# A change to a kernel

A Trainium2 kernel in raw Bass. Each change is traced through the code before it is run; then its result is given, and at the end why.

## The inputs

From the reference program:

~~~python
D_MODEL = 1024
BATCH = 1
SEQ = 512
DEPTH = 1
DEC_BATCH = 8
DEC_SEQ = 8
PAST_LEN = 4096
PAGE_SIZE = 128
N_META = 16
D_RNN = D_MODEL
RG_BLOCKS = 16
RG_BS = D_RNN // RG_BLOCKS
CONV_W = 4
RG_C = 8.0
GLA_HEADS = 4
GLA_DK = D_MODEL // 2 // GLA_HEADS
GLA_DV = D_MODEL // GLA_HEADS
GLA_RANK = 16
GLA_TAU = 16.0
GLA_CHUNK = 16
PEER_HEADS = 8
PEER_NKEYS = 128
PEER_EXPERTS = PEER_NKEYS * PEER_NKEYS
PEER_TOPK = 16
PEER_DQ = 256
PEER_BLOCK = 256
EPS = 1e-6
IN_SIZES = (D_RNN, D_RNN, GLA_HEADS * GLA_DK, GLA_HEADS * GLA_DK, GLA_HEADS * GLA_DV, GLA_HEADS * GLA_DV, GLA_RANK, D_MODEL, D_MODEL)
D_IN = D_RNN * 2 + GLA_HEADS * GLA_DK * 2 + GLA_HEADS * GLA_DV * 2 + GLA_RANK + D_MODEL * 2
kernel_name = 'hawk_gla_peer_hybrid_step'
F32 = jnp.float32
_drawn_inputs = setup_inputs
def setup_inputs(seed: int = 0) -> dict:
    key = jax.random.key(seed)
    ks = jax.random.split(key, 32)
    nrm = lambda i, shape, s: jax.random.normal(ks[i], shape, F32) * s
    u_lam = jax.random.uniform(ks[12], (DEPTH, D_RNN), F32, 0.9, 0.999)
    return {
        'x_prompt': nrm(0, (BATCH, SEQ, D_MODEL), 1.0),
        'x_sample': nrm(1, (DEC_BATCH, DEC_SEQ, D_MODEL), 1.0),
        'state_conv': nrm(2, (DEPTH, DEC_BATCH, CONV_W - 1, D_RNN), 1.0),
        'state_rglru': nrm(3, (DEPTH, DEC_BATCH, D_RNN), 0.5),
        'state_gla': nrm(4, (DEPTH, DEC_BATCH, GLA_HEADS, GLA_DK, GLA_DV), 0.3),
        'meta': nrm(5, (N_META, D_MODEL), 1.0),
        'norm1_g': 1.0 + nrm(6, (DEPTH, D_MODEL), 0.02),
        'w_in': nrm(7, (DEPTH, D_MODEL, D_IN), D_MODEL ** -0.5),
        'conv_w': nrm(8, (DEPTH, CONV_W, D_RNN), CONV_W ** -0.5),
        'conv_b': nrm(9, (DEPTH, D_RNN), 0.02),
        'rg_wa': nrm(10, (DEPTH, RG_BLOCKS, RG_BS, RG_BS), RG_BS ** -0.5),
        'rg_ba': nrm(11, (DEPTH, D_RNN), 0.02),
        'rg_wx': nrm(13, (DEPTH, RG_BLOCKS, RG_BS, RG_BS), RG_BS ** -0.5),
        'rg_bx': nrm(14, (DEPTH, D_RNN), 0.02),
        'rg_lam': jnp.log(u_lam) - jnp.log1p(-u_lam),
        'gla_wg': nrm(15, (DEPTH, GLA_RANK, GLA_HEADS * GLA_DK), GLA_RANK ** -0.5),
        'gla_bg': nrm(16, (DEPTH, GLA_HEADS * GLA_DK), 0.5),
        'gla_norm_g': 1.0 + nrm(17, (DEPTH, GLA_DV), 0.02),
        'w_pa': nrm(18, (DEPTH, D_RNN, D_MODEL), D_RNN ** -0.5),
        'w_pb': nrm(19, (DEPTH, GLA_HEADS * GLA_DV, D_MODEL), (GLA_HEADS * GLA_DV) ** -0.5),
        'w_out': nrm(20, (DEPTH, D_MODEL, D_MODEL), D_MODEL ** -0.5),
        'norm2_g': 1.0 + nrm(21, (DEPTH, D_MODEL), 0.02),
        'peer_wq': nrm(22, (DEPTH, D_MODEL, PEER_HEADS * PEER_DQ), D_MODEL ** -0.5),
        'peer_k1': nrm(23, (DEPTH, PEER_HEADS, PEER_NKEYS, PEER_DQ // 2), (PEER_DQ // 2) ** -0.5),
        'peer_k2': nrm(24, (DEPTH, PEER_HEADS, PEER_NKEYS, PEER_DQ // 2), (PEER_DQ // 2) ** -0.5),
        'peer_u': nrm(25, (DEPTH, PEER_EXPERTS, D_MODEL), D_MODEL ** -0.5),
        'peer_v': nrm(26, (DEPTH, PEER_EXPERTS, D_MODEL), PEER_HEADS ** -0.5),
        'normf_g': 1.0 + nrm(27, (D_MODEL,), 0.02),
    }
def setup_inputs(seed=0):
    import zlib
    import numpy as np
    out = dict(_drawn_inputs(seed))
    spreads = {}
    factors = {'rg_ba': 8.0, 'rg_bx': 7.768, 'gla_norm_g': 3.06, 'normf_g': 9.625, 'norm2_g': 2.903}
    for name, (base, spread) in spreads.items():
        noise = np.random.default_rng([zlib.crc32(name.encode()), seed]).standard_normal(out[name].shape)
        drawn = base * np.exp(spread * noise) if base else spread * noise
        out[name] = __import__('jax').numpy.asarray(drawn.astype(out[name].dtype))
    for name, factor in factors.items():
        out[name] = (out[name] * factor).astype(out[name].dtype)
    return out
~~~

## The kernel

This version passes the check below. Parts that the changes do not touch are left out, as marked.

~~~python
import numpy as np
import concourse.bass as bass
from concourse import mybir
from concourse.bass import ds
F32 = mybir.dt.float32
F32R = mybir.dt.float32r
U8 = mybir.dt.uint8
U32 = mybir.dt.uint32
ALU = mybir.AluOpType
ACT = mybir.ActivationFunctionType
AX = mybir.AxisListType.X
P = 128
D = 1024
KT = D // P
META, SEQ = 16, 512
NSEQ, DEC = 8, 8
TP = META + SEQ
T = TP + NSEQ * DEC
H2 = T // 2
TO = T - META
HO = TO // 2
OLAST = TO % P
EPS = 1e-6
HEADS, DK, DV, RANK = 4, 128, 256, 16
CT = (T + P - 1) // P
LAST = T - (CT - 1) * P
PREST = TP - (CT - 1) * P
# ... lines 28 to 30 left out
NGB = TO // GB
QT = 4
BQ = GB // QT
# ... lines 34 to 37 left out
N_Q, N_K, N_V, N_XA, N_ZA, N_R, N_GZ, N_PA, N_PB, N_OUT, N_WQ, N_U, N_D, N_END = (
# ... lines 39 to 42 left out
assert NGB == 2 * LOOP2 and TAIL == 4 and LOOP1 % 4 == 0
CONSTS = 16 * 8
def level_span(lv):
    hs = HALF[lv - 1]
    return (CT - 1) * P if hs > DEC else TP if hs == DEC else T
def level_tiles(lv):
    last = LAST if lv == 0 else level_span(lv) - (CT - 1) * P
# ... lines 50 to 60 left out
def build(nc, xT, trunk, up, down, cols, masks, ident, reset, segmask, iota, wgl, wg, gates, keys, conv0, h0,
          gla0, a_dram, g_dram, s_dram, yT, conv_out, h_out, gla_p, gla_s):
    def sem(name):
        return nc.semaphore(name).__enter__()
    base = 16512
    TB = KT * T * 4
    def at(name, shape, dt, off):
        return nc.alloc_sbuf_tensor_at(name, shape, dt, offset=base + off)
# ... lines 69 to 74 left out
    small = at("small", [P, 64], F32, o_const + 512)
# ... lines 76 to 78 left out
    rstd = at("rstd", [P, T], F32, o_const + 2560)
    o_x = o_const + 2560 + 2368
    x = at("x", [P, KT, T], F32, o_x)
    o_h = o_x + TB
    h_hi = at("h_hi", [P, KT, T], F32R, o_h)
    h_lo = at("h_lo", [P, KT, T], F32R, o_h + TB)
    r3 = o_h + 2 * TB
    r4 = r3 + TB
    r5 = r4 + CT * D * 4
    r6 = r5 + TB
    XPW = 3 + TP + NSEQ * (3 + DEC)
    r7 = r6 + KT * XPW * 4 + 32
    hn_raw = at("hn_raw", [P, KT, T], F32, r3)
    qk = at("qk", [P, KT, T], F32, r3)
    y_hi = at("y_hi", [P, KT, TO], F32R, r3)
    v_nat = at("v_nat", [P, CT, D], F32, r4)
    y_lo = at("y_lo", [P, KT, TO], F32R, r4)
    vT = at("vT", [P, KT, T], F32, r5)
    zed = [at(f"zed{i}", [P, HEADS, T], F32, r5 + i * TB // 2) for i in range(2)]
    o = at("o", [P, KT, T], F32, r5)
    hn2_raw = at("hn2_raw", [P, KT, T], F32, r6)
    xpad = at("xpad", [P, KT, XPW], F32, r6)
    g7 = r7
    attn = at("attn", [P, CT, HEADS, P], F32, g7)
# ... lines 103 to 109 stand in the diff
    k_seg = at("k_seg", [P, HEADS * DK], F32, g7 + 35072)
    end_cum = at("end_cum", [P, HEADS, 16], F32, g7 + 37120)
    segm = at("segm", [P, NSEQ], F32, o_const + 768)
    assert base + g7 + 37408 < 229368, g7
    wgl_sb = at("wgl_sb", [P, KT, RANK], F32, g7 + 19712)
    wg_sb = at("wg_sb", [RANK, HEADS * DK], F32, g7 + 20224)
    glT = at("glT", [RANK, T], F32, g7 + 22272)
    rst = at("rst", [P, T], F32, g7 + 24640)
# ... lines 118 to 142 stand in the diff
    scores = at("scores", [P, CT, 16, NK], F32, s3)
    oh2 = [at(f"oh2{i}", [P, QT, NK], F32R, s3 + 2048 * i) for i in range(RING)]
    oh1 = [at(f"oh1{i}", [P, QT, 2, NK], F32R, s3 + 8192 + 4096 * i) for i in range(RING)]
    row1 = [at(f"row1{i}", [P, QT, NK], F32, s3 + 45568 + 2048 * i) for i in range(RING)]
    gst = [at(f"gst{i}", [P, NK, GB], F32, s3 + 24576 + 8192 * i) for i in range(2)]
    g_hi = at("g_hi", [P, TO], F32R, s3 + 40960)
    g_lo = at("g_lo", [P, TO], F32, s3 + 40960 + 2304)
    s4 = s3 + 49152
    keys_sb = at("keys_sb", [P, PH, 2, NK], F32, s4)
    qh = [at(f"qh{i}", [P, 2, TO], F32, s4 + 8192 + 4736 * i) for i in range(2)]
    work = at("work", [P, 16, NK], F32, s4)
    cand = at("cand", [P, PH, TOPK, TOPK], F32, s4 + 8192)
    pick = at("pick", [P, PH, TOPK, TOPK], F32, s4 + 16384)
    ast = [at(f"ast{i}", [P, TO], F32, s4 + 24576 + 2368 * i) for i in range(4)]
    s5 = s4 + 24576 + 4 * 2368
    chosen = at("chosen", [P, CT, 3, P], F32, s5)
    chT = at("chT", [P, 3, TO], F32, s5 + 7680)
# ... lines 160 to 168 left out
    assert base + s6 + 6304 < 229368
    CB = E1G * TO * 4
    c_off = [o_h, o_h + CB] + [s3 + i * CB for i in range(5)] + [s5 + 7680 + 3 * TO * 4]
    place = ((7, 0), (5, 1), (3, 2), (4, 6))
    c_act, c_gate, c_hi, c_lo = (
        [at(f"{name}{i}", shape, dt, c_off[where[i]]) for i in range(2)] for name, shape, dt, where in (
            ("c_act", [P, E1G, TO], F32, place[0]), ("c_gate", [P, NGB, E1G, GB], F32, place[1]),
            ("c_hi", [P, E1G, TO], F32R, place[2]), ("c_lo", [P, E1G, TO], F32R, place[3])))
    assert 3 * CB >= 53760 and s3 + 4 * CB <= s4 + 24576 and s3 + 5 * CB <= c_off[7] and base + c_off[7] + CB < 229368
    assert base + o_h + 8 * TB + 2368 < 229368
    yraw = at("yraw", [P, KT, TO], F32, o_h)
    ps = nc.alloc_psum_tensor("ps", [P, 8, 512], F32)
    def pair(p):
        return ps[:, 2 * p:2 * p + 2, 0:H2]
    def opair(p):
        return ps[:, 2 * p:2 * p + 2, 0:HO]
    def halves(ap):
        return ap.rearrange("p (a b) -> p a b", a=2)
    def block(buf, m):
        return buf[:, ds(m, 1), :].rearrange("p o (a b) -> p (o a) b", a=2)
    def f(ap):
        return ap.bitcast(F32)
# ... lines 191 to 196 stand in the diff
    x_in = [sem(f"x_in{i}") for i in range(4)]
    sig_stored, zsa_in, sr_in, zsb_in = (sem(n) for n in ("sig_stored", "zsa_in", "sr_in", "zsb_in"))
    const_in = sem("const_in")
    rgw_in = sem("rgw_in")
    keys_in = sem("keys_in")
    raw_in = [sem(f"raw_in{i}") for i in range(4)]
    w_hi_done = sem("w_hi_done")
    w_split = sem("w_split")
    tile_done = sem("tile_done")
    pair_free = [sem(f"pair_free{i}") for i in range(2)]
    ones_set = sem("ones_set")
    masks_in = sem("masks_in")
    passed = sem("passed")
    sq_done, sq_used, ms_done, rms_done, nrm_done, hi_done, lo_done = (
        sem(n) for n in ("sq_done", "sq_used", "ms_done", "rms_done", "nrm_done", "hi_done", "lo_done"))
    dve_step, act_step = sem("dve_step"), sem("act_step")
    gl_done, gl_copied, z_done, z_read, lsig, cum_done = (
        sem(n) for n in ("gl_done", "gl_copied", "z_done", "z_read", "lsig", "cum_done"))
    vt_done, vt_copied = sem("vt_done"), sem("vt_copied")
    diff_done, exp_done, zed_done, zed_used, a_done, a_copied = (
        sem(n) for n in ("diff_done", "exp_done", "zed_done", "zed_used", "a_done", "a_copied"))
# ... lines 218 to 225 stand in the diff
        sem(n) for n in ("tap0", "conv_done", "gates_done", "ri_done", "ae_done", "w2_done", "sq2_done", "ya_done",
                         "yhi_done", "ylo_done"))
    states_done, mix_done, small_out = sem("states_done"), sem("mix_done"), sem("small_out")
    lam_abs, lam_exp = sem("lam_abs"), sem("lam_exp")
    sc_done, sc_copied = sem("sc_done"), sem("sc_copied")
    top_step, picked, gate_exp, chosen_done, ct_done, bank_read = (
        sem(n) for n in ("top_step", "picked", "gate_exp", "chosen_done", "ct_done", "bank_read"))
    a_stored = [sem(f"a_stored{i}") for i in range(4)]
    gparts_done, oh_done, ohg_done, g_mm, g_part, g_first = (
        sem(n) for n in ("gparts_done", "oh_done", "ohg_done", "g_mm", "g_part", "g_first"))
    g_stored = [sem(f"g_stored{i}") for i in range(2)]
    c_in = [sem(f"c_in{i}") for i in range(2)]
    c_raw, c_hi_done, c_lo_done = sem("c_raw"), sem("c_hi_done"), sem("c_lo_done")
    d_free = [sem(f"d_free{i}") for i in range(4)]
    y_done, y_out = sem("y_done"), sem("y_out")
    blk = nc.Block()
    with blk as b:
# ... lines 243 to 269 left out
        def _(pool):
            def split(j, n, free=True):
# ... lines 272 to 274 left out
                pool.sem_inc(passed, 1)
                nc.gpsimd.tensor_scalar(w_hi[j % 2][:, :, :], w_raw[j][:, :, :], 1.0, 1.0, ALU.mult, ALU.mult
# ... lines 277 to 286 left out
        def _(pe):
            def product(j, n, hi, lo, p, ready=None, every=False):
# ... lines 289 to 291 left out
                t0 = hi.shape[2] - 2 * w
                for k in range(KT):
                    if ready:
                        ready(k)
                    for part, (wt, act) in enumerate(((w_hi[s], hi), (w_hi[s], lo), (w_lo[s], hi))):
                        for a in range(2):
                            last = nc.tensor.matmul(
                                ps[:, 2 * p + a, 0:w], wt[:, k, :], act[:, k, t0 + a * w:t0 + (a + 1) * w],
# ... lines 300 to 306 left out
            def norm(r):
                pe.wait_ge(sq_used, KT * (r + 1))
                w = H2 if r == 0 else HO
                for a in range(2):
                    last = nc.tensor.matmul(ps[:, 4 + a, 0:w], ones[:, :], rstd[:, T - (2 - a) * w:T - (1 - a) * w],
# ... lines 312 to 315 left out
            def tile(n, act=(h_hi, h_lo)):
                pe.wait_ge(pair_free[n % 2], n // 2 + 1)
                product(n, n, *act, n % 2)
# ... lines 319 to 324 left out
            for a in range(2):
                for k in range(KT):
                    last = nc.tensor.matmul(ps[0:RANK, 4 + a, 0:H2], wgl_sb[:, k, :],
# ... lines 328 to 330 left out
            for h in range(HEADS):
                if h >= 2:
                    pe.wait_ge(z_read, 2 * (h - 1))
                for a in range(2):
                    last = nc.tensor.matmul(ps[:, 4 + 2 * (h % 2) + a, 0:H2], wg_sb[:, h * DK:(h + 1) * DK],
# ... lines 336 to 340 left out
            pe.wait_ge(z_read, 2 * HEADS)
            for c in range(CT):
                w = P if c < CT - 1 else LAST
                if c >= 2:
                    pe.wait_ge(vt_copied, c - 1)
                for m in range(KT):
                    last = nc.tensor.transpose(ps[0:w, 4 + 2 * (c % 2) + m // 4, (m % 4) * P:(m % 4 + 1) * P],
# ... lines 348 to 351 left out
            turn = 0
            for lv in range(8):
                tile(N_ZA + lv)
                if lv:
                    pe.wait_ge(zed_done, lv)
                for c, w in level_tiles(lv):
                    if turn >= 4:
                        pe.wait_ge(a_copied, turn - 3)
                    for h in range(HEADS):
                        z, zk = (qk, HEADS + h) if lv == 0 else (zed[lv % 2], h)
                        last = nc.tensor.matmul(ps[0:w, 4 + turn % 4, h * P:h * P + w], z[:, zk, c * P:c * P + w],
# ... lines 363 to 368 stand in the diff
                w, np_ = (P, P) if c < CT - 1 else (LAST, PREST)
                if c:
                    pe.wait_ge(s_done, 2 * c)
                for h in range(HEADS):
# ... lines 373 to 379 stand in the diff
                    h, d = g // 2, g % 2
                    b0 = 4 + g // 4
                    c0 = (g % 4) * P
                    last = nc.tensor.matmul(ps[:, b0, c0:c0 + w], v_nat[0:w, c, g * P:(g + 1) * P],
                                            attn[0:w, c, h, 0:w], start=True, stop=c == 0)
                    if c:
                        last = nc.tensor.matmul(ps[:, b0, c0:c0 + np_], st_p[:, h, d * P:(d + 1) * P],
                                                qk[:, h, c * P:c * P + np_], start=False, stop=True)
                last.then_inc(o_done, 1)
                pe.wait_ge(k_nat_done, c + 1)
                for hp in range(2):
                    for h in (2 * hp, 2 * hp + 1):
                        last = nc.tensor.matmul(ps[:, 7 - hp, (h % 2) * DV:(h % 2 + 1) * DV],
                                                k_nat[0:np_, h * DK:(h + 1) * DK],
                                                v_nat[0:np_, c, h * DV:(h + 1) * DV], start=True, stop=True)
# ... lines 395 to 408 stand in the diff
                pe.wait_ge(s_done, 2 * (CT + s))
                for hp in range(2):
                    for h in (2 * hp, 2 * hp + 1):
                        last = nc.tensor.matmul(ps[:, 7 - hp, (h % 2) * DV:(h % 2 + 1) * DV],
                                                k_seg[0:LAST, h * DK:(h + 1) * DK],
                                                v_nat[0:LAST, CT - 1, h * DV:(h + 1) * DV], start=True, stop=True)
                    last.then_inc(u_done, 1)
            pe.wait_ge(s_done, 2 * (CT + NSEQ))
            pe.wait_ge(o_norm, 1)
            pe.wait_ge(rgw_in, 16 * 3)
            for k in range(KT):
# ... lines 420 to 422 left out
                for g in range(2):
                    for a in range(2):
                        last = nc.tensor.matmul(ps[:, 4 + 2 * g + a, 0:H2], gate_w[:, g, k, :],
                                                xc[:, a * H2:(a + 1) * H2], start=True, stop=True)
# ... lines 427 to 430 left out
            for m in range(KT):
# ... lines 432 to 434 left out
                if m < HEADS:
# ... lines 436 to 438 left out
                    for d in range(2):
                        pe.wait_ge(osq_done, 2 * h + d + 1)
                        for a in range(2):
                            last = nc.tensor.matmul(ps[:, 4 + 2 * (h % 2) + a, 0:HO], ones[:, :],
# ... lines 443 to 449 left out
            with pe.Fori(0, PH // 2) as i:
                for j in range(4):
# ... lines 452 to 459 left out
                    for c in range(CT):
                        w = P if c < CT - 1 else OLAST
                        for side in range(2):
                            last = nc.tensor.matmul(
                                ps[0:w, 4 + c // 2, ((c % 2) * 2 + side) * P:((c % 2) * 2 + side + 1) * P],
# ... lines 465 to 471 left out
            for c in range(CT):
# ... lines 473 to 475 left out
                for q in range(3):
                    last = nc.tensor.transpose(ps[:, 4 + c % 4, q * P:q * P + w], chosen[0:w, c, q, :],
                                               idt[0:w, 0:w])
                last.then_inc(ct_done, 1)
            def gate_quad(q, n):
# ... lines 481 to 483 left out
                for t in range(QT):
                    last = nc.tensor.matmul(ps[:, 4 + 2 * (q % 2) + t // 2, (t % 2) * 2 * P:(t % 2 + 1) * 2 * P],
# ... lines 486 to 509 left out
        def _(act):
# ... lines 511 to 514 left out
            loads = ((col[:, :], cols), (idt[:, :], ident), (iot[:, :], iota), (lmask_in[:, :, :], masks),
                     (rst[:, :], reset), (segm[:, :], segmask), (wgl_sb[:, :, :], wgl), (wg_sb[:, :], wg))
            assert CONSTS == 16 * len(loads)
            for dst, src in loads:
                act.dma_start(dst, src).then_inc(const_in, 16)
            for p in range(2):
                act.sem_inc(pair_free[p], 1)
            for j in range(4):
                act.sem_inc(a_stored[j], 16)
            for j in range(2):
                act.sem_inc(g_stored[j], 16)
            epsc = small[:, 40:41]
            def norm(r, raw, split=True):
                t0 = META if r else 0
                for k in range(KT):
                    if r == 0:
                        act.wait_ge(x_in[k // 2], 16)
                    elif r == 1:
# ... lines 533 to 537 left out
                    A(sq[:, t0:], x[:, k, t0:], ACT.Square).then_inc(sq_done, 1)
                act.wait_ge(ms_done, r + 1)
                A(halves(rstd[:, t0:]), opair(2) if r else pair(2), ACT.Sqrt, bias=epsc, scale=1.0 / D
                  ).then_inc(rms_done, 1)
                if split:
                    for k in range(KT):
                        act.wait_ge(nrm_done, 8 * r + k + 1)
                        A(h_hi[:, k, t0:], raw[:, k, t0:], ACT.Copy).then_inc(hi_done, 1)
# ... lines 546 to 548 left out
            A(small[:, 16:24], small[:, 16:24], ACT.Exp, scale=-1.0).then_inc(lam_exp, 1)
            act.wait_ge(const_in, CONSTS)
            for h in range(HEADS):
# ... lines 552 to 554 left out
            act.wait_ge(z_read, 2 * HEADS)
            step(A(gtmp[:, :, :], gtmp[:, :, :], ACT.Exp, scale=-1.0), 1)
            A(gtmp[:, :, :], gtmp[:, :, :], ACT.Ln, bias=1.0).then_inc(lsig, 1)
            for n in range(8):
# ... lines 559 to 561 left out
                A(halves(qk[:, n, :]), pair(n % 2), ACT.Copy, scale=DK ** -0.5 if n < 4 else 1.0
# ... lines 563 to 568 left out
            def xa_tile(m):
                p = m % 2
                act.wait_ge(tile_done, N_XA + m + 1)
                A(xpad[:, m, 3:3 + H2], ps[:, 2 * p, 0:H2], ACT.Copy)
                A(xpad[:, m, 3 + H2:3 + TP], ps[:, 2 * p + 1, 0:TP - H2], ACT.Copy)
                A(xpad[:, m, 3 + TP:].rearrange("p (s c) -> p s c", s=NSEQ)[:, :, 3:],
                  ps[:, 2 * p + 1, TP - H2:H2].rearrange("p (s c) -> p s c", s=NSEQ), ACT.Copy
# ... lines 576 to 586 left out
            def to_dram(n, slot, func):
                act.wait_ge(tile_done, n + 1)
                if slot:
                    act.wait_ge(sig_stored, 16 * slot)
                A(halves(stg[:, :]), opair(n % 2), func).then_inc(pair_free[n % 2], 1)
                act.wait_ge(pair_free[n % 2], n // 2 + 2)
                act.dma_start(s_dram[slot, :, :], stg[:, :]).then_inc(sig_stored, 16)
            for m in range(KT):
                to_dram(N_ZA + m, m, ACT.Sigmoid)
                if 3 <= m + 2 <= 7:
                    level_exp(m + 2)
            act.wait_ge(a_done, TURNS)
            act.wait_ge(zed_done, 8)
# ... lines 600 to 645 stand in the diff
                    act.wait_ge(w2_done, 1 + 3 * k)
                A(halves(rr[:, :]), pair(2), ACT.Sigmoid, bias=c_("ba", k)).then_inc(ri_done, 1)
                A(halves(ii[:, :]), pair(3), ACT.Sigmoid, bias=c_("bx", k)).then_inc(ri_done, 1)
                act.wait_ge(ri_done, 2 * k + 2)
                A(aa[:, :], rr[:, :], ACT.Exp, scale=small[:, k:k + 1]).then_inc(ae_done, 1)
                A(rr[:, :], rr[:, :], ACT.Tanh, scale=small[:, 8 + k:9 + k]).then_inc(ae_done, 1)
                act.wait_ge(w2_done, 1 + 3 * k + 1)
                A(rr[:, :], rr[:, :], ACT.Sqrt).then_inc(sq2_done, 1)
                if k < KT - 1:
# ... lines 655 to 660 stand in the diff
                to_dram(n + 1, 2 * KT + k, ACT.Sigmoid)
            act.wait_ge(sig_stored, 16 * 3 * KT)
            def from_dram(dst, first, done):
                act.dma_start(dst[:, :, :], s_dram[first:first + KT, :, :].rearrange("k p t -> p k t")
                              ).then_inc(done, 16)
            act.wait_ge(tile_done, N_PA)
            from_dram(zsa, 0, zsa_in)
            act.wait_ge(ylo_done, KT)
            from_dram(sr, KT, sr_in)
            act.wait_ge(states_done, 1)
            act.dma_start(conv_out, cfin[:, :, :, :]).then_inc(small_out, 16)
            act.dma_start(h_out, hfin[:, :, :]).then_inc(small_out, 16)
            for h in range(HEADS):
# ... lines 674 to 678 left out
                if h:
                    act.wait_ge(o_norm, 1 + 2 * h)
                A(halves(rstd[:, META:]), opair(2 + h % 2), ACT.Sqrt, bias=epsc, scale=1.0 / DV).then_inc(orms_done, 1)
# ... lines 682 to 716 left out
            for c in range(CT):
                act.wait_ge(ct_done, c + 1)
                w = P if c < CT - 1 else OLAST
                A(chT[:, :, c * P:c * P + w], ps[:, 4 + c % 4, 0:3 * P].rearrange("p (q t) -> p q t", q=3)[:, :, 0:w],
# ... lines 721 to 751 left out
            act.sem_inc(c_in[0], 16)
# ... lines 753 to 786 left out
        def _(dve):
            V = nc.vector
            n_step = [0]
            def link(ins):
                n_step[0] += 1
                ins.then_inc(dve_step, 1)
                dve.wait_ge(dve_step, n_step[0])
            V.memset(small[:, 40:41], EPS)
            V.memset(ones[:, :], 1.0).then_inc(ones_set, 1)
            def squares(r, k):
                t0 = META if r else 0
                dve.wait_ge(sq_done, KT * r + k + 1)
                if k == 0:
                    V.tensor_copy(rstd[:, t0:], sq[:, t0:]).then_inc(sq_used, 1)
                    return
                dve.wait_ge(sq_used, KT * r + k)
                V.tensor_tensor(rstd[:, t0:], rstd[:, t0:], sq[:, t0:], ALU.add).then_inc(sq_used, 1)
            def norm(r, raw, g, split=True):
                dve.wait_ge(rms_done, r + 1)
                t0 = META if r else 0
                link(V.reciprocal(rstd[:, t0:], rstd[:, t0:]))
                for k in range(KT):
                    V.scalar_tensor_tensor(raw[:, k, t0 if split else 0:], x[:, k, t0:], c_(g, k), rstd[:, t0:],
                                           ALU.mult, ALU.mult
# ... lines 811 to 815 left out
            def lo(r, raw, k):
                dve.wait_ge(hi_done, 8 * r + k + 1)
                t0 = META if r else 0
                V.tensor_tensor(h_lo[:, k, t0:], raw[:, k, t0:], f(h_hi[:, k, t0:]), ALU.subtract
# ... lines 820 to 825 left out
            V.scalar_tensor_tensor(small[:, 16:24], lam, -1.0, lam, ALU.mult, ALU.max).then_inc(lam_abs, 1)
            norm(0, hn_raw, "norm1")
            dve.wait_ge(gl_done, 1)
            V.tensor_copy(halves(glT[:, :]), ps[0:RANK, 4:6, 0:H2]).then_inc(gl_copied, 1)
            dve.wait_ge(lsig, 1)
            link(V.scalar_tensor_tensor(gtmp[:, :, :].rearrange("p h t -> p (h t)"),
                                        cum[:, :, :].rearrange("p h t -> p (h t)"), 0.0,
                                        gtmp[:, :, :].rearrange("p h t -> p (h t)"), ALU.min, ALU.subtract))
            link(V.tensor_scalar(gtmp[:, :, :], gtmp[:, :, :], 1.0 / 16.0, None, ALU.mult))
            for h in range(HEADS):
                last = V.tensor_tensor_scan(cum[:, h, :], rst[:, :], gtmp[:, h, :], 0.0, ALU.mult, ALU.add)
            link(last)
            link(V.memset(attn[:, :, :, :], 0.0))
            V.memset(st_p[:, :, :], 0.0)
            for c in range(CT):
                w = P if c < CT - 1 else LAST
                dve.wait_ge(vt_done, c + 1)
                V.tensor_copy(v_nat[0:w, c, :].rearrange("p (a n) -> p a n", a=2),
                              ps[0:w, 4 + 2 * (c % 2):6 + 2 * (c % 2), :]).then_inc(vt_copied, 1)
            def level_views(buf, heads, lv):
# ... lines 846 to 848 left out
                if span == T:
# ... lines 850 to 855 left out
            all_h = slice(0, HEADS)
# ... lines 857 to 864 left out
            def mults(lv):
                dve.wait_ge(exp_done, lv)
                z = zed[lv % 2]
                for (z0, z1, _), (_, q1, _), (k0, _, _) in zip(
                        level_views(z, all_h, lv), level_views(qk, all_h, lv),
                        level_views(qk, slice(HEADS, 2 * HEADS), lv)):
                    V.tensor_tensor(z0, z0, k0, ALU.mult)
                    last = V.tensor_tensor(z1, z1, q1, ALU.mult)
                last.then_inc(zed_done, 1)
            turn = [0]
            def keep(lv):
                for c, w in level_tiles(lv):
                    dve.wait_ge(a_done, turn[0] + 1)
                    bank = ps[0:w, 4 + turn[0] % 4, :].rearrange("p (h t) -> p h t", h=HEADS)[:, :, 0:w]
                    V.copy_predicated(attn[0:w, c, :, 0:w],
                                      lmask[0:w, lv, 0:w].unsqueeze(1).to_broadcast([w, HEADS, w]), bank
# ... lines 881 to 896 left out
            for h in range(HEADS):
                V.tensor_copy(end_cum[:, h, 0:CT - 1], cum[:, h, 0:(CT - 1) * P].rearrange("p (c t) -> p c t", t=P)[:, :, P - 1])
                V.tensor_copy(end_cum[:, h, CT - 1:CT], cum[:, h, TP - 1:TP])
                last = V.tensor_copy(end_cum[:, h, CT:CT + NSEQ], cum[:, h, TP:].rearrange("p (s t) -> p s t", t=DEC)[:, :, DEC - 1])
            link(last)
            keep(7)
            for h in range(HEADS):
                for lo_, n, w, e in ((0, CT - 1, P, 0), ((CT - 1) * P, 1, PREST, CT - 1), (TP, NSEQ, DEC, CT)):
                    last = V.tensor_tensor(
                        zed[1][:, h, lo_:lo_ + n * w].rearrange("p (n t) -> p n t", t=w),
                        end_cum[:, h, e:e + n].unsqueeze(2).to_broadcast([P, n, w]),
# ... lines 908 to 910 left out
            V.tensor_tensor(qk[:, 0:HEADS, :], qk[:, 0:HEADS, :], zed[0][:, :, :], ALU.mult).then_inc(qe_done, 1)
            dve.wait_ge(qe_exp, 2)
            V.tensor_tensor(qk[:, HEADS:, :], qk[:, HEADS:, :], zed[1][:, :, :], ALU.mult).then_inc(qe_done, 1)
            dve.wait_ge(end_done, 1)
            for c in range(CT):
                for hp in range(2):
                    dve.wait_ge(u_done, 2 * c + hp + 1)
                    if c:
                        dve.wait_ge(o_done, c + 1)
                        dve.wait_ge(s_done, 2 * c + hp)
                    for h in (2 * hp, 2 * hp + 1):
# ... lines 922 to 946 stand in the diff
            link(V.reciprocal(zz, zz))
            link(V.tensor_tensor(zz, zz, e_, ALU.mult))
            link(V.tensor_tensor(z2, zz, zz, ALU.mult))
            link(V.memset(acc, 1.0 / 17))
            for q in (15, 13, 11, 9, 7, 5, 3, 1):
                link(V.tensor_tensor(acc, acc, z2, ALU.mult))
                link(V.tensor_scalar(acc, acc, 1.0 / q, None, ALU.add))
            link(V.tensor_tensor(acc, acc, zz, ALU.mult))
# ... lines 955 to 967 stand in the diff
                dve.wait_ge(tap0, 2 * k + 2)
                for tap in (2, 1, 0):
                    w = c_(f"cw{tap}", k)
                    a_ = V.scalar_tensor_tensor(xc[:, 0:TP], xpad[:, k, tap:tap + TP], w, xc[:, 0:TP],
                                                ALU.mult, ALU.add)
                    if tap == 0:
                        a_.then_inc(conv_done, 1)
                    b_ = V.scalar_tensor_tensor(cs, xs[:, :, tap:tap + DEC], w, cs, ALU.mult, ALU.add)
# ... lines 976 to 981 stand in the diff
                dve.wait_ge(conv_done, 2 * k + 2)
                link(V.tensor_tensor(ii[:, :], ii[:, :], xc[:, :], ALU.mult))
                dve.wait_ge(ae_done, 2 * k + 2)
                if k:
                    dve.wait_ge(ya_done, k)
                link(V.tensor_tensor(hh[:, :], aa[:, :], aa[:, :], ALU.mult))
                link(V.scalar_tensor_tensor(rr[:, :], hh[:, :], 1.0, rr[:, :], ALU.add, ALU.mult))
                V.tensor_scalar(rr[:, :], rr[:, :], 2.0 ** -100, None, ALU.max).then_inc(w2_done, 1)
                as_ = aa[:, TP:].rearrange("p (s c) -> p s c", s=NSEQ)[:, :, 0]
                us_ = ii[:, TP:].rearrange("p (s c) -> p s c", s=NSEQ)[:, :, 0]
                link(V.tensor_tensor(h0sb[:, k, :], h0sb[:, k, :], as_, ALU.mult))
                dve.wait_ge(sq2_done, k + 1)
                link(V.tensor_tensor(ii[:, :], ii[:, :], rr[:, :], ALU.mult))
                link(V.tensor_tensor(us_, us_, h0sb[:, k, :], ALU.add))
                link(V.memset(as_, 0.0))
                V.tensor_tensor_scan(hh[:, :], aa[:, :], ii[:, :], 0.0, ALU.mult, ALU.add).then_inc(w2_done, 1)
                if k < KT - 1:
                    taps(k + 1)
                dve.wait_ge(w2_done, 1 + 3 * k + 2)
                V.tensor_copy(hfin[:, k, 0:1], hh[:, TP - 1:TP])
                V.tensor_copy(hfin[:, k, 1:], hh[:, TP:].rearrange("p (s c) -> p s c", s=NSEQ)[:, :, DEC - 1]
                              ).then_inc(w2_done, 1)
                dve.wait_ge(pair_free[0], (N_GZ + 2 * k) // 2 + 2)
                V.tensor_tensor(ga[:, k, :], ga[:, k, :], hh[:, META:], ALU.mult).then_inc(ya_done, 1)
                dve.wait_ge(yhi_done, k + 1)
                V.tensor_tensor(y_lo[:, k, :], ga[:, k, :], f(y_hi[:, k, :]), ALU.subtract).then_inc(ylo_done, 1)
            dve.wait_ge(w2_done, 1 + 3 * KT)
            dve.sem_inc(states_done, 1)
            dve.wait_ge(zsa_in, 16)
            for m in range(KT):
                n = N_PA + m
                dve.wait_ge(tile_done, n + 1)
                V.tensor_tensor(halves(mix[:, m, :]), opair(n % 2), halves(zsa[:, m, :]), ALU.mult
# ... lines 1015 to 1017 left out
                if m <= HEADS:
                    h = m - 1
                    dve.wait_ge(orms_done, h + 1)
                    link(V.reciprocal(rstd[:, META:], rstd[:, META:]))
                    for d in range(2):
                        oh = o[:, 2 * h + d, META:]
                        V.scalar_tensor_tensor(oh, oh, c_("gng", d), rstd[:, META:],
                                               ALU.mult, ALU.mult).then_inc(o_norm, 1)
                    dve.wait_ge(o_norm, 1 + 2 * (h + 1))
                    dve.wait_ge(sr_in, 16)
                    for k in (2 * h, 2 * h + 1):
                        V.tensor_tensor(o[:, k, META:], o[:, k, META:], sr[:, k, :], ALU.mult).then_inc(ya_done, 1)
                if m >= HEADS:
                    for k in (2 * (m - HEADS), 2 * (m - HEADS) + 1):
# ... lines 1032 to 1035 left out
            for m in range(KT):
                n = N_PB + m
                dve.wait_ge(tile_done, n + 1)
                V.tensor_tensor(halves(prod), opair(n % 2), halves(zsb[:, m, :]), ALU.mult
                                ).then_inc(pair_free[n % 2], 1)
                dve.wait_ge(pair_free[n % 2], n // 2 + 2)
                V.tensor_tensor(mix[:, m, :], mix[:, m, :], prod, ALU.add).then_inc(mix_done, 1)
                dve.wait_ge(yhi_done, 2 * KT + m + 1)
                V.tensor_tensor(y_lo[:, m, :], mix[:, m, :], f(y_hi[:, m, :]), ALU.subtract).then_inc(ylo_done, 1)
            for m in range(KT):
                n = N_OUT + m
                dve.wait_ge(tile_done, n + 1)
                V.tensor_tensor(halves(x[:, m, META:]), halves(x[:, m, META:]), opair(m % 2), ALU.add
# ... lines 1049 to 1056 left out
            with dve.Fori(0, PH) as i:
                dve.wait_ge(sc_done, i + 1)
                for part in range(3):
                    nt = 2 if part < 2 else 1
                    w = P if part < 2 else OLAST
                    V.tensor_copy(
                        scores[0:w, 2 * part:2 * part + nt, ds(i * 2, 2), :],
                        ps[0:w, 4 + part, 0:nt * 2 * P].rearrange("p (c s k) -> p c s k", c=nt, s=2)
# ... lines 1065 to 1068 left out
            with dve.Fori(0, CT) as i:
                n_top = [0]
                def then(ins):
# ... lines 1072 to 1074 left out
                    dve.sem_inc(passed, 1)
# ... lines 1076 to 1117 left out
            dve.sem_inc(picked, 1)
# ... lines 1119 to 1141 left out
            def gather_gates(q, n, blkno):
                dve.wait_ge(g_part, n + 1)
                gates_, parts = quad_views(q)
                t0 = QT * (q % BQ)
                V.tensor_tensor(c_gate[0][:, ds(blkno, 1), :, t0:t0 + QT].rearrange("p o e t -> p (o t) e"),
                                gates_[:, :, 0:E1G], parts[:, :, 0, 0:E1G], ALU.add).then_inc(g_first, 1)
                dve.wait_ge(g_first, n + 1)
                V.tensor_tensor(gates_, gates_, parts[:, :, 0, :], ALU.add).then_inc(bank_read, 1)
# ... lines 1150 to 1159 left out
            def prepare(gg, g):
                dve.wait_ge(c_in[gg], (g - gg) * 16 + 32)
                for k in range(E1G + 1):
                    if k < E1G:
                        a3 = c_act[gg][:, k, :].rearrange("p (b t) -> p b t", t=GB)
                        V.tensor_tensor(a3, a3, c_gate[gg][:, :, k, :], ALU.mult).then_inc(c_raw, 1)
# ... lines 1166 to 1175 left out
            for p in range(2):
                dve.wait_ge(pair_free[p], N_D // 2 + 1)
                dve.sem_inc(d_free[p], 1)
            dve.wait_ge(bank_read, CT + BQ * NGB)
            for p in range(2, 4):
                dve.sem_inc(d_free[p], 1)
# ... lines 1182 to 1198 left out
def kernel(**inputs):
# ... lines 1200 to 1207 left out
    xa, ga, q, k, v, r, gl, za, zb = (win[:, offs[i]:offs[i + 1]] for i in range(9))
# ... lines 1209 to 1226 left out
    gates = np.zeros((P, 2, KT, P), f4)
# ... lines 1228 to 1261 left out
~~~

## The check

Each version is built for the chip and then run in the instruction-level simulator with its race detector on. The run must end, and the outputs must be finite and agree with the reference within bounds. A version can fail by a data race, a semaphore race, a deadlock, NaN or inf, wrong values, a read of memory that it has not written, or a refusal by the build. The simulator fills memory that was never written with NaN and refuses most reads of bytes that still belong to an earlier tile.

## Change 1, to the kernel above

~~~diff
--- before.py
+++ after.py
@@ -103,7 +103,9 @@
     gtmp = at("gtmp", [P, HEADS, T], F32, g7)
     cum = at("cum", [P, HEADS, T], F32, g7 + 10240)
     st_p = at("st_p", [P, HEADS, DV], F32, g7 + 19712)
-    st_s = [at(f"st_s{i}", [P, HEADS, DV], F32, g7 + 23808 + 4096 * i) for i in range(2)]
+    SB = 4
+    st_s = [at(f"st_s{i}", [P, HEADS, DV], F32, (g7 + 23808, g7 + 27904, r3 + TB // 2, r3 + TB // 2 + 4096)[i])
+            for i in range(SB)]
     lmask_in = at("lmask_in", [P, 8, P], F32, r5)
     lmask = at("lmask", [P, 8, P], U8, g7 + 32000)
     k_nat = at("k_nat", [P, HEADS * DK], F32, g7 + 33024)
@@ -118,25 +120,26 @@
     sq = at("sq", [P, T], F32, o_h + 8 * TB)
     stg = at("stg", [P, TO], F32, g7 + 37408)
     assert base + g7 + 37408 + 2368 < 229368
-    ga = at("ga", [P, KT, TO], F32, r7)
+    ga = at("ga", [P, KT, TO], F32, r7 + 18432)
     sr = at("sr", [P, KT, TO], F32, r7)
     zsb = at("zsb", [P, KT, TO], F32, r7)
     mix = at("mix", [P, KT, TO], F32, o_h)
     zsa = at("zsa", [P, KT, TO], F32, o_h + TB)
     y2_hi = at("y2_hi", [P, KT, TO], F32R, r6)
     t7 = r7 + TB
-    xc = at("xc", [P, T], F32, t7)
-    rr = at("rr", [P, T], F32, t7 + 2368)
-    ii = at("ii", [P, T], F32, t7 + 2 * 2368)
-    aa = at("aa", [P, T], F32, t7 + 3 * 2368)
+    xc = at("xc", [P, T], F32, r7)
+    rr = at("rr", [P, T], F32, r7 + 2368)
+    ii = at("ii", [P, T], F32, r7 + 2 * 2368)
+    aa = at("aa", [P, T], F32, r7 + 3 * 2368)
     y2_lo = at("y2_lo", [P, KT, TO], F32R, t7)
     sq_o = at("sq_o", [P, 2, TO], F32, r6)
-    c0sb = at("c0sb", [P, KT, NSEQ, 3], F32, t7 + 9472)
-    gate_w = at("gate_w", [P, 2, KT, P], F32, t7 + 10240)
-    h0sb = at("h0sb", [P, KT, NSEQ], F32, r4 + TB)
+    c0sb = at("c0sb", [P, KT, NSEQ, 3], F32, r7 + 9472)
+    gate_w = at("gate_w", [P, 2, KT, P], F32, r7 + 10240)
+    h0sb = at("h0sb", [P, KT, NSEQ], F32, g7 + 39776)
+    assert base + g7 + 39776 + 256 < 229368
     hfin = at("hfin", [P, KT, 1 + NSEQ], F32, r4 + TB + 256)
     cfin = at("cfin", [P, KT, 1 + NSEQ, 3], F32, r4 + TB + 544)
-    assert t7 + 18432 <= g7 + 37408 and TB + 544 + 864 <= CT * D * 4
+    assert t7 + 18432 <= g7 + 37408 and TO * KT * 4 == 18432 and TB + 544 + 864 <= CT * D * 4
     hh = rstd
     prod = rstd[:, META:]
     s3 = r3
@@ -191,6 +194,8 @@
     def quad_views(q):
         place_ = gst[q // BQ][:, :, QT * (q % BQ):QT * (q % BQ + 1)].rearrange("p e t -> p t e")
         return place_, ps[:, 4 + 2 * (q % 2):6 + 2 * (q % 2), :].rearrange("p a (t s e) -> p (a t) s e", s=2, e=NK)
+    R_FIRST, R_AT, R_BY = 2, (0, 1, 2, 3), (0, 3)
+    assert R_FIRST + len(R_AT) + len(R_BY) == KT
     def c_(name, k=0):
         j = COLS[name] + k
         return col[:, j:j + 1]
@@ -218,8 +223,8 @@
     end_done, qe_exp, qe_done, kT_done, k_nat_done, o_done, o_copied, u_done, s_done, kseg_done, si_done = (
         sem(n) for n in ("end_done", "qe_exp", "qe_done", "kT_done", "k_nat_done", "o_done", "o_copied", "u_done",
                          "s_done", "kseg_done", "si_done"))
-    gla_in = [sem(f"gla_in{i}") for i in range(2)]
-    gla_out = [sem(f"gla_out{i}") for i in range(2)]
+    gla_in = [sem(f"gla_in{i}") for i in range(SB)]
+    gla_out = [sem(f"gla_out{i}") for i in range(SB)]
     glap_out = sem("glap_out")
     osq_done, osq_used, orms_done, o_norm = (sem(n) for n in ("osq_done", "osq_used", "orms_done", "o_norm"))
     tap0, conv_done, gates_done, ri_done, ae_done, w2_done, sq2_done, ya_done, yhi_done, ylo_done = (
@@ -363,6 +368,8 @@
                                                 z[:, h, c * P:c * P + w], start=True, stop=True)
                     last.then_inc(a_done, 1)
                     turn += 1
+            for n in range(R_FIRST):
+                tile(N_R + n)
             pe.wait_ge(a_copied, turn)
             pe.wait_ge(qe_done, 2)
             for c in range(CT):
@@ -373,7 +380,8 @@
                     last = nc.tensor.transpose(ps[0:w, 6, h * P:(h + 1) * P], qk[:, HEADS + h, c * P:c * P + w],
                                                idt[:, :])
                 last.then_inc(kT_done, 1)
-                tile(N_R + c)
+                if c in R_AT:
+                    tile(N_R + R_FIRST + R_AT.index(c))
                 if c:
                     pe.wait_ge(o_copied, c)
                 for g in range(2 * HEADS):
@@ -395,14 +403,14 @@
                     last.then_inc(u_done, 1)
             pe.wait_ge(o_copied, CT)
             for s in range(NSEQ):
-                if s % 2 == 0 and CT + s // 2 < KT:
-                    tile(N_R + CT + s // 2)
-                pe.wait_ge(gla_in[s % 2], 16 * (s // 2 + 1))
+                if s in R_BY:
+                    tile(N_R + KT - len(R_BY) + R_BY.index(s))
+                pe.wait_ge(gla_in[s % SB], 16 * (s // SB + 1))
                 for g in range(2 * HEADS):
                     h, d = g // 2, g % 2
                     t0 = TP + s * DEC
                     last = nc.tensor.matmul(ps[:, 4, g * 64 + s * DEC:g * 64 + (s + 1) * DEC],
-                                            st_s[s % 2][:, h, d * P:(d + 1) * P], qk[:, h, t0:t0 + DEC],
+                                            st_s[s % SB][:, h, d * P:(d + 1) * P], qk[:, h, t0:t0 + DEC],
                                             start=True, stop=True)
                 last.then_inc(si_done, 1)
                 pe.wait_ge(kseg_done, s + 1)
@@ -600,46 +608,54 @@
             A(zed[0][:, :, :], cum[:, :, :], ACT.Exp).then_inc(qe_exp, 1)
             A(zed[1][:, :, :], zed[1][:, :, :], ACT.Exp).then_inc(qe_exp, 1)
             A(end_cum[:, :, 0:CT + NSEQ], end_cum[:, :, 0:CT + NSEQ], ACT.Exp).then_inc(end_done, 1)
+            def state_in(s):
+                act.dma_start(st_s[s % SB][:, :, :], gla0[s].rearrange("h k v -> k h v")
+                              ).then_inc(gla_in[s % SB], 16)
             for s in range(2):
-                act.dma_start(st_s[s][:, :, :], gla0[s].rearrange("h k v -> k h v")).then_inc(gla_in[s], 16)
+                state_in(s)
+            for n in range(R_FIRST):
+                to_dram(N_R + n, KT + n, ACT.Silu)
             for c in range(CT):
                 w = P if c < CT - 1 else LAST
                 act.wait_ge(kT_done, c + 1)
                 if c:
                     act.wait_ge(u_done, 2 * c)
                 A(k_nat[0:w, :], ps[0:w, 6, :], ACT.Copy).then_inc(k_nat_done, 1)
-                to_dram(N_R + c, KT + c, ACT.Silu)
+                if c == CT - 1:
+                    for s in range(2, SB):
+                        state_in(s)
+                if c in R_AT:
+                    n = R_FIRST + R_AT.index(c)
+                    to_dram(N_R + n, KT + n, ACT.Silu)
                 act.wait_ge(o_done, c + 1)
                 if c == 0:
                     act.wait_ge(qe_done, 2)
                 A(o[:, :, c * P:c * P + w],
                   ps[:, 4:6, :].rearrange("p a (g t) -> p (a g) t", g=4)[:, :, 0:w], ACT.Copy).then_inc(o_copied, 1)
-            for s in range(NSEQ):
-                if s % 2 == 0 and CT + s // 2 < KT:
-                    to_dram(N_R + CT + s // 2, KT + CT + s // 2, ACT.Silu)
-                act.wait_ge(s_done, 2 * (CT + s + 1))
-                act.dma_start(gla_s[s].rearrange("h k v -> k h v"), st_s[s % 2][:, :, :]
-                              ).then_inc(gla_out[s % 2], 16)
-                if s + 2 < NSEQ:
-                    act.wait_ge(gla_out[s % 2], 16 * (s // 2 + 1))
-                    act.dma_start(st_s[s % 2][:, :, :], gla0[s + 2].rearrange("h k v -> k h v")
-                                  ).then_inc(gla_in[s % 2], 16)
-            act.dma_start(gla_p.rearrange("h k v -> k h v"), st_p[:, :, :]).then_inc(glap_out, 16)
-            act.wait_ge(glap_out, 16)
-            for i in range(2):
-                act.wait_ge(gla_out[i], 16 * (NSEQ // 2))
-            act.dma_start(gate_w[:, :, :, :], gates).then_inc(rgw_in, 16)
             act.dma_start(c0sb[:, :, :, :], conv0).then_inc(rgw_in, 16)
             act.dma_start(h0sb[:, :, :], h0).then_inc(rgw_in, 16)
-            act.wait_ge(rgw_in, 16 * 3)
-            act.wait_ge(w2_done, 1)
+            act.dma_start(gate_w[:, :, :, :], gates).then_inc(rgw_in, 16)
             def first_tap(k):
                 A(xc[:, 0:TP], xpad[:, k, 3:3 + TP], ACT.Identity, bias=c_("cb", k), scale=c_("cw3", k)
                   ).then_inc(tap0, 1)
                 A(xc[:, TP:].rearrange("p (s c) -> p s c", s=NSEQ),
                   xpad[:, k, 3 + TP:].rearrange("p (s c) -> p s c", s=NSEQ)[:, :, 3:],
                   ACT.Identity, bias=c_("cb", k), scale=c_("cw3", k)).then_inc(tap0, 1)
-            first_tap(0)
+            for s in range(NSEQ):
+                if s in R_BY:
+                    n = KT - len(R_BY) + R_BY.index(s)
+                    to_dram(N_R + n, KT + n, ACT.Silu)
+                act.wait_ge(s_done, 2 * (CT + s + 1))
+                act.dma_start(gla_s[s].rearrange("h k v -> k h v"), st_s[s % SB][:, :, :]
+                              ).then_inc(gla_out[s % SB], 16)
+                if s == 0:
+                    act.dma_start(gla_p.rearrange("h k v -> k h v"), st_p[:, :, :]).then_inc(glap_out, 16)
+                elif s - 1 + SB < NSEQ:
+                    act.wait_ge(gla_out[(s - 1) % SB], 16 * ((s - 1) // SB + 1))
+                    state_in(s - 1 + SB)
+                if s == NSEQ - 2:
+                    act.wait_ge(w2_done, 1)
+                    first_tap(0)
             for k in range(KT):
                 act.wait_ge(gates_done, k + 1)
                 if k:
@@ -655,6 +671,10 @@
                     first_tap(k + 1)
                 n = N_GZ + 2 * k
                 act.wait_ge(tile_done, n + 1)
+                if k == 0:
+                    act.wait_ge(glap_out, 16)
+                    for i in range(SB):
+                        act.wait_ge(gla_out[i], 16 * (NSEQ // SB))
                 A(halves(ga[:, k, :]), opair(0), ACT.Gelu).then_inc(pair_free[0], 1)
                 act.wait_ge(ya_done, k + 1)
                 A(y_hi[:, k, :], ga[:, k, :], ACT.Copy).then_inc(yhi_done, 1)
@@ -922,25 +942,6 @@
                         last = V.scalar_tensor_tensor(st_p[:, h, :], st_p[:, h, :], end_cum[:, h, c:c + 1],
                                                       ps[:, 7 - hp, (h % 2) * DV:(h % 2 + 1) * DV], ALU.mult, ALU.add)
                     last.then_inc(s_done, 1)
-            for s in range(NSEQ):
-                if s:
-                    dve.wait_ge(u_done, 2 * (CT + s))
-                else:
-                    dve.wait_ge(k_nat_done, CT)
-                V.tensor_scalar(k_seg[0:LAST, :], k_nat[0:LAST, :], segm[0:LAST, s:s + 1], None, ALU.mult
-                                ).then_inc(kseg_done, 1)
-                dve.wait_ge(si_done, s + 1)
-                for hp in range(2):
-                    dve.wait_ge(u_done, 2 * (CT + s) + hp + 1)
-                    for h in (2 * hp, 2 * hp + 1):
-                        last = V.scalar_tensor_tensor(st_s[s % 2][:, h, :], st_s[s % 2][:, h, :],
-                                                      end_cum[:, h, CT + s:CT + s + 1],
-                                                      ps[:, 7 - hp, (h % 2) * DV:(h % 2 + 1) * DV], ALU.mult, ALU.add)
-                    last.then_inc(s_done, 1)
-            dve.wait_ge(o_copied, CT)
-            V.tensor_tensor(o[:, :, TP:], o[:, :, TP:], ps[:, 4, :].rearrange("p (g t) -> p g t", t=NSEQ * DEC),
-                            ALU.add).then_inc(o_norm, 1)
-            dve.wait_ge(rgw_in, 16 * 3)
             dve.wait_ge(lam_exp, 1)
             e_, zz, z2, acc, rate = (small[:, 8 * q:8 * q + 8] for q in (2, 3, 4, 6, 0))
             link(V.tensor_scalar(zz, e_, 2.0, None, ALU.add))
@@ -955,13 +956,16 @@
             link(V.tensor_scalar(zz, lam, -1.0, 0.0, ALU.mult, ALU.max))
             link(V.scalar_tensor_tensor(acc, acc, 2.0, zz, ALU.mult, ALU.add))
             link(V.tensor_scalar(rate, acc, -8.0, None, ALU.mult))
-            V.tensor_scalar(small[:, 8:16], acc, 8.0, None, ALU.mult).then_inc(w2_done, 1)
-            V.memset(xpad[:, :, 0:3], 0.0)
-            link(V.tensor_copy(xpad[:, :, 3 + TP:].rearrange("p k (s c) -> p k s c", s=NSEQ)[:, :, :, 0:3],
-                               c0sb[:, :, :, :]))
-            V.tensor_copy(cfin[:, :, 0, :], xpad[:, :, TP:TP + 3])
-            link(V.tensor_copy(cfin[:, :, 1:, :],
-                               xpad[:, :, 3 + TP:].rearrange("p k (s c) -> p k s c", s=NSEQ)[:, :, :, DEC:]))
+            link(V.tensor_scalar(small[:, 8:16], acc, 8.0, None, ALU.mult))
+            def conv_inputs():
+                dve.wait_ge(rgw_in, 16 * 3)
+                V.memset(xpad[:, :, 0:3], 0.0)
+                link(V.tensor_copy(xpad[:, :, 3 + TP:].rearrange("p k (s c) -> p k s c", s=NSEQ)[:, :, :, 0:3],
+                                   c0sb[:, :, :, :]))
+                V.tensor_copy(cfin[:, :, 0, :], xpad[:, :, TP:TP + 3])
+                link(V.tensor_copy(cfin[:, :, 1:, :],
+                                   xpad[:, :, 3 + TP:].rearrange("p k (s c) -> p k s c", s=NSEQ)[:, :, :, DEC:]))
+                dve.sem_inc(w2_done, 1)
             def taps(k):
                 xs = xpad[:, k, 3 + TP:].rearrange("p (s c) -> p s c", s=NSEQ)
                 cs = xc[:, TP:].rearrange("p (s c) -> p s c", s=NSEQ)
@@ -976,6 +980,26 @@
                     if tap:
                         link(b_)
                 b_.then_inc(conv_done, 1)
+            for s in range(NSEQ):
+                if s:
+                    dve.wait_ge(u_done, 2 * (CT + s))
+                else:
+                    dve.wait_ge(k_nat_done, CT)
+                if s == NSEQ - 2:
+                    conv_inputs()
+                V.tensor_scalar(k_seg[0:LAST, :], k_nat[0:LAST, :], segm[0:LAST, s:s + 1], None, ALU.mult
+                                ).then_inc(kseg_done, 1)
+                dve.wait_ge(si_done, s + 1)
+                for hp in range(2):
+                    dve.wait_ge(u_done, 2 * (CT + s) + hp + 1)
+                    for h in (2 * hp, 2 * hp + 1):
+                        last = V.scalar_tensor_tensor(st_s[s % SB][:, h, :], st_s[s % SB][:, h, :],
+                                                      end_cum[:, h, CT + s:CT + s + 1],
+                                                      ps[:, 7 - hp, (h % 2) * DV:(h % 2 + 1) * DV], ALU.mult, ALU.add)
+                    last.then_inc(s_done, 1)
+            dve.wait_ge(o_copied, CT)
+            V.tensor_tensor(o[:, :, TP:], o[:, :, TP:], ps[:, 4, :].rearrange("p (g t) -> p g t", t=NSEQ * DEC),
+                            ALU.add).then_inc(o_norm, 1)
             taps(0)
             for k in range(KT):
                 dve.wait_ge(ri_done, 2 * k + 2)
~~~

### Trace

1. The diff in order.
   - `st_s` grows from 2 to 4 buffers, and the new two sit at `r3 + TB // 2` and 4096 bytes above.
   - `ga` moves to `r7 + 18432`.
   - `xc`, `rr`, `ii`, `aa`, `c0sb` and `gate_w` move from `t7` to `r7`.
   - `h0sb` moves to `g7 + 39776`, while `hfin` and `cfin` stay at `r4 + TB + 256` and `+ 544`.
   - `R_FIRST`, `R_AT` and `R_BY` redistribute the N_R tiles.
   - `gla_in` and `gla_out` become 4 semaphores each.
   - PE: two R tiles come before the chunks, four in chunks 0 to 3, two at s = 0 and 3. State indices become `s % SB`.
   - ACT: `state_in`, earlier loads of `c0sb`, `h0sb` and `gate_w`, `first_tap(0)` at s = 6, and the `glap_out`/`gla_out` waits moved to k = 0.
   - DVE: the lambda arithmetic moves before the sample loop, and `conv_inputs()` is called inside it at s = 6.

2. Sizes: T = 592, TP = 528, TO = 576, CT = 5, LAST = 80, PREST = 16, TB = 18944, `v_nat` = 20480 bytes. `r7` is `r3 + 78208`. Is there space for `h0sb`? base + g7 + 40032 comes to 196512 + o_const. The lines that set `o_const` are left out, so the total cannot be formed. If four raw and four split weight tiles of 4096 bytes are all that precede it, the total is 229280, under 229368. Nothing printed refutes the fit.

3. Do the new `st_s[2]` and `st_s[3]` hit live data? They span r3 + 9472 to r3 + 17664, which lies inside `qk[:, 4:8]`, the K half. Its last reader is the PE transpose of chunk 4. `state_in(2)` and `state_in(3)` run on ACT after `act.wait_ge(kT_done, c + 1)` with c = 4. The sample matmuls read only `qk[:, h]` for h below 4. The later `y_hi` write comes after `gla_out[i]` reaches 32. Closed.

4. State ring counts. Slots 0 to 3 load s = 0..3, each semaphore to 16. At ACT s = 1 the wait is `gla_out[0]` >= 16, then state 4 loads. At s = 4 the wait is `gla_out[3]` >= 16, then state 7 loads. At s = 5, s - 1 + 4 = 8 stops it. PE at s = 4 wants `gla_in[0]` >= 32, which that load gives. Each semaphore has one transfer in flight at a time, and the final count is 16 * 2 = 32 on every `gla_out`. The full multiples of 16 are what the Trainium skill's DMA page requires for landed data. No cycle appears: ACT at s = 1 depends only on the DVE update of s = 1 and on the store of state 0, already issued.

5. R tiles. PE order is 0, 1, then 2 to 5 at c = 0..3, then 6 and 7 at s = 0 and 3. ACT uses the same numbers in the same order, with slots KT + n rising by one, so `sig_stored >= 16 * slot` still matches. Tile 2 on PE waits for the pair that ACT frees in `to_dram(N_R + 0)`, issued before the chunk loop. Those tiles use banks 0 to 3, apart from banks 4 to 7 of the chunk work.

6. Loads into `r7`. `c0sb` at r7 + 9472 to 10240 lies over `attn` chunk 4, whose last read ends with `o_done` = 5, awaited by ACT before the DMA. `gate_w` at 10240 to 18432 lies over `cum`; its exponentials and DVE readers precede `qe_done` = 2, also awaited. `xc` at s = 6 lies over `attn`, already finished. `h0sb` starts where `stg` ends, at g7 + 39776. These close.

7. `ga` covers r7 + 18432 to 36864, over `st_p`, the first two `st_s`, `k_nat` and most of `k_seg`. The first write at k = 0 comes after `glap_out` and all `gla_out`. The PE reads of `k_nat` and `k_seg` precede the `s_done` values behind those stores. `sr` ends exactly at r7 + 18432 and misses it.

8. DVE lambda block: `lam_exp` was incremented early by ACT, and each operation is linked. `w2_done` still receives exactly one increment before the k loop, now from `dve.sem_inc` after a linked copy. ACT's `w2_done >= 1` at s = 6 follows s_done = 24, and DVE ran `conv_inputs` before that. Progress holds.

9. What does `conv_inputs` write at s = 6, and who still reads there? It writes `xpad`, and it also writes `cfin[:, :, 0, :]` and `cfin[:, :, 1:, :]`. `cfin` is at r4 + 19488 and is 8 * 9 * 3 * 4 = 864 bytes, ending at r4 + 20352. `v_nat` starts at r4, and chunk 4 occupies 16384 to 20480. The overlap starts 3104 bytes into chunk 4, elements 776 to 991, inside head 3 (768 to 1023).

10. Is chunk 4 of `v_nat` dead by then? The PE sample loop reads `v_nat[0:LAST, CT - 1, h * DV:(h + 1) * DV]` for every s to 7. At s = 6 DVE waits `u_done >= 22`, covering s = 0..5. It then runs `conv_inputs()`, and only afterwards issues `k_seg` with `kseg_done` = 7. PE waits for `kseg_done >= s + 1` = 7 before the s = 6 product, so s = 6 and s = 7 read the bytes after `cfin` is in them. Before the change both copies stood after the whole loop. The move of `h0sb` out of this region protects `v_nat` from that load, but `cfin` stayed.

11. Could the mask hide it? `segm` should select the segment's tokens, rows 64 to 71 for s = 6 and 72 to 79 for s = 7. `cfin` is written on all 128 partitions, so those rows are replaced too. The selected V values become convolution tails in columns 8 to 223 of head 3.

12. Could this be a race instead? Earlier PE reads of `v_nat` end at `u_done` = 22. The last `cfin` copy is linked, the first precedes it on the same in-order engine, and `kseg_done` orders the PE reads after both. The order is definite. The replacement data is finite: `xpad` was filled from projections and `c0sb`, and all 9 groups of `cfin` are written. All bytes in question have been written, and address aliasing is used throughout, so a refused read is less likely than bad numbers.

13. Effect: the DVE update for s = 6 and 7 adds K^T times wrong V into `st_s[2]` and `st_s[3]`, which are stored to `gla_s`. V entries of order one are replaced by unrelated values across 216 of 256 columns. The error is on every schedule and far above rounding. Ring, tiles and moved buffers otherwise hold, so the forecast is finite wrong values in the last two sample states of head 3.

Verdict before the run: it gives wrong values (chance of passing: 4 in 100).

### Result

The version read memory that it had not written, or went out of bounds.

~~~text
RuntimeError: Attempt to read data for sbuf tensor v_nat_69 (id: 26) accessed memory that's potentially conflicting with
  - cfin_113 (line 68, 
~~~

## Trying a fix

Steps 9 and 10 found it. The read of `v_nat_69` (id 26) is PE's sample product on chunk 4; `cfin_113` is the overlay that `conv_inputs()` writes at s = 6, and line 68 is likely inside `at`. The message is cut there. The `cfin` copies must follow the loop.

~~~diff
--- before.py
+++ after.py
@@ -963,7 +963,4 @@
                 link(V.tensor_copy(xpad[:, :, 3 + TP:].rearrange("p k (s c) -> p k s c", s=NSEQ)[:, :, :, 0:3],
                                    c0sb[:, :, :, :]))
-                V.tensor_copy(cfin[:, :, 0, :], xpad[:, :, TP:TP + 3])
-                link(V.tensor_copy(cfin[:, :, 1:, :],
-                                   xpad[:, :, 3 + TP:].rearrange("p k (s c) -> p k s c", s=NSEQ)[:, :, :, DEC:]))
                 dve.sem_inc(w2_done, 1)
             def taps(k):
@@ -1001,4 +998,7 @@
             V.tensor_tensor(o[:, :, TP:], o[:, :, TP:], ps[:, 4, :].rearrange("p (g t) -> p g t", t=NSEQ * DEC),
                             ALU.add).then_inc(o_norm, 1)
+            V.tensor_copy(cfin[:, :, 0, :], xpad[:, :, TP:TP + 3])
+            link(V.tensor_copy(cfin[:, :, 1:, :],
+                               xpad[:, :, 3 + TP:].rearrange("p k (s c) -> p k s c", s=NSEQ)[:, :, :, DEC:]))
             taps(0)
             for k in range(KT):
~~~

After the loop DVE has passed `u_done` >= 26, so every product that reads `v_nat` is complete before `cfin` is written. `xpad` still holds its tails, and `states_done` still follows the copies. `w2_done` keeps one increment, behind the linked `c0sb` copy, so `first_tap(0)` still starts at s = 6. No address or count changes. The remaining risk is another moved buffer meeting a reader in left-out lines; the printed ones hold. Chance of passing: 88 in 100.

The patched version passed the check.

The run confirms that `v_nat` can be read to the end of the sample loop once both `cfin` copies follow it; the patched version was not run on a chip. The patch cures the fault and leaves the address of `cfin` alone. It gives up running these copies inside the sample loop, and `taps(0)` now waits behind them. The rest of `conv_inputs()` stays at s = 6.

## Why change 1 failed

The check's own rule decides the case: the simulator refuses most reads of bytes that belong to another tensor, and writing `cfin` makes them such bytes. Before the change, the copies stood after the whole sample loop, where no read of `v_nat` was left. The ownership rule is the check's. The overwrite follows from the code, so a chip would multiply `cfin` data as V (not run).

The trace in hindsight. Steps 9 and 10 found the cause, and their bytes, elements and counts recount correctly. Step 12 went wrong: "address aliasing is used throughout, so a refused read is less likely than bad numbers". It assumed that bytes rewritten under another name remain readable under the old one.

The check states that the simulator "refuses most reads of bytes that still belong to an earlier tile". The passing kernel's aliases do not contradict this: in the places the trace examined, the old name's reads end before the new name writes. Here `cfin` writes first and `v_nat` is read after, with no new write under `v_nat`. That was enough to foresee the refused read.

Step 13 then described the outputs of a run that never reaches them. Its damage to the last two states applies to a chip (not run). It also leans on step 11's reading of `segm`, whose contents are not printed.

Step 6 has a harmless slip. `stg` is 576 * 4 = 2304 bytes and ends at g7 + 39712, so `h0sb` at g7 + 39776 starts 64 bytes after it, not where it ends.

To carry over. When a write to an aliased buffer is moved earlier, compare its bytes with every later read under the other name. If such a read follows with no rewrite under its own name, this simulator in most cases refuses it before any wrong value reaches an output.
